# A change to a kernel

A Trainium2 kernel in Tile. Each change is traced through the code before it is run; then its result is given, and at the end why.

## The inputs

From the reference program:

~~~python
D_MODEL = 2048
BATCH = 1
SEQ = 256
DEPTH = 1
SSM_EXPAND = 2
D_INNER = SSM_EXPAND * D_MODEL
SSM_HEAD_DIM = 64
SSM_HEADS = D_INNER // SSM_HEAD_DIM
SSM_GROUPS = 8
SSM_HEADS_PER_GROUP = SSM_HEADS // SSM_GROUPS
SSM_STATE = 128
SSM_CONV = 4
SSM_CHUNK = 256
D_XBC = D_INNER + 2 * SSM_GROUPS * SSM_STATE
ATTN_HEAD_DIM = 128
ATTN_HEADS = D_MODEL // ATTN_HEAD_DIM
D_ATTN = ATTN_HEADS * ATTN_HEAD_DIM
MOBA_BLOCK = 256
MOBA_TOPK = 3
MOBA_QCHUNK = 32
REL_BUCKETS = 32
REL_MAX_DIST = 128
D_FF = 5632
FFN_CONV = 3
EPS = 1e-6
IN_SPLITS = (D_INNER, D_XBC, SSM_HEADS, D_ATTN, D_ATTN, D_ATTN, 2 * D_MODEL)
D_IN_PROJ = sum(IN_SPLITS)
kernel_name = "hybrid_ssd_moba_convffn"
_drawn_inputs = setup_inputs
def setup_inputs(seed: int = 0) -> dict:
    key = jax.random.key(seed)
    ks = jax.random.split(key, 24)
    f32 = jnp.float32
    def nrm(k, shape, scale):
        return jax.random.normal(k, shape, f32) * scale
    dt0 = jnp.exp(jax.random.uniform(ks[5], (DEPTH, SSM_HEADS), f32, math.log(1e-3), math.log(1e-1)))
    return {
        "x": nrm(ks[0], (BATCH, SEQ, D_MODEL), 1.0),
        "attn_norm_w": 1.0 + nrm(ks[1], (DEPTH, D_MODEL), 0.02),
        "w_in": nrm(ks[2], (DEPTH, D_MODEL, D_IN_PROJ), D_MODEL ** -0.5),
        "b_gate": nrm(ks[3], (DEPTH, 2 * D_MODEL), 0.02),
        "ssm_conv_w": nrm(ks[4], (DEPTH, SSM_CONV, D_XBC), SSM_CONV ** -0.5),
        "ssm_conv_b": nrm(ks[6], (DEPTH, D_XBC), 0.02),
        "ssm_dt_bias": dt0 + jnp.log(-jnp.expm1(-dt0)),
        "ssm_a_log": jnp.log(jax.random.uniform(ks[7], (DEPTH, SSM_HEADS), f32, 1.0, 16.0)),
        "ssm_d": 1.0 + nrm(ks[8], (DEPTH, SSM_HEADS), 0.1),
        "ssm_norm_w": 1.0 + nrm(ks[9], (DEPTH, D_INNER), 0.02),
        "q_norm_w": 1.0 + nrm(ks[10], (DEPTH, ATTN_HEAD_DIM), 0.02),
        "k_norm_w": 1.0 + nrm(ks[11], (DEPTH, ATTN_HEAD_DIM), 0.02),
        "rel_bias": nrm(ks[12], (REL_BUCKETS, ATTN_HEADS), 0.5),
        "w_ssm_out": nrm(ks[13], (DEPTH, D_INNER, D_MODEL), D_INNER ** -0.5),
        "w_attn_out": nrm(ks[14], (DEPTH, D_ATTN, D_MODEL), D_ATTN ** -0.5),
        "w_out": nrm(ks[15], (DEPTH, D_MODEL, D_MODEL), D_MODEL ** -0.5),
        "ffn_norm_w": 1.0 + nrm(ks[16], (DEPTH, D_MODEL), 0.02),
        "w_up": nrm(ks[17], (DEPTH, D_MODEL, 2 * D_FF), D_MODEL ** -0.5),
        "ffn_conv_w": nrm(ks[18], (DEPTH, FFN_CONV, 2 * D_FF), FFN_CONV ** -0.5),
        "ffn_conv_b": nrm(ks[19], (DEPTH, 2 * D_FF), 0.02),
        "w_down": nrm(ks[20], (DEPTH, D_FF, D_MODEL), D_FF ** -0.5),
    }
def setup_inputs(seed=0):
    import zlib
    import numpy as np
    out = dict(_drawn_inputs(seed))
    spreads = {}
    factors = {'attn_norm_w': 3.18,
     'b_gate': 8.0,
     'ssm_conv_b': 3.889,
     'ssm_norm_w': 5.463,
     'q_norm_w': 8.0,
     'k_norm_w': 8.0,
     'ffn_norm_w': 4.356,
     'ffn_conv_b': 4.303,
     'ssm_d': 42.442}
    for name, (base, spread) in spreads.items():
        noise = np.random.default_rng([zlib.crc32(name.encode()), seed]).standard_normal(out[name].shape)
        drawn = base * np.exp(spread * noise) if base else spread * noise
        out[name] = __import__('jax').numpy.asarray(drawn.astype(out[name].dtype))
    for name, factor in factors.items():
        out[name] = (out[name] * factor).astype(out[name].dtype)
    return out
~~~

## The kernel

This version passes the check below. Parts that the changes do not touch are left out, as marked.

~~~python
import math
import numpy as np
import concourse.bass as bass
import concourse.tile as tile
from concourse import mybir
F32 = mybir.dt.float32
F32R = mybir.dt.float32r
AF = mybir.ActivationFunctionType
ALU = mybir.AluOpType
AX = mybir.AxisListType
MUL, ADD, SUB, MAX, MIN = ALU.mult, ALU.add, ALU.subtract, ALU.max, ALU.min
DM, T, DI, G, NS, H, HD, DFF = 2048, 256, 4096, 8, 128, 16, 128, 5632
KT = DM // 128
DXBC = DI + 2 * G * NS
NFF = DFF // 128
EPS = 1e-6
LN_EXP = "natural_log_exp_and_others"
NEG = -1.0e30
REL_BUCKETS, REL_MAX_DIST = 32, 128
_SMALL = {}
def _small_layout():
    off = 0
    for name, n in (("attn_w", 16), ("ffn_w", 16), ("conv_w", 192), ("conv_b", 48),
                    ("ssm_norm", 32), ("ssm_d", 32), ("qn", 1), ("kn", 1), ("dt_bias", 1), ("a_log", 1),
                    ("fconv_w", 264), ("fconv_b", 88), ("zero", 4), ("ident", 128), ("tri", 128)):
        _SMALL[name] = (off, n)
        off += n
    return off
NSMALL = _small_layout()
# ... lines 30 to 43 left out
def _cm(w, c0, n):
    k = w.shape[0] // 128
    v = w[:, c0:c0 + n * 128].reshape(k, 128, n, 128).transpose(2, 1, 0, 3)
    return np.ascontiguousarray(v).reshape(n, 128, k * 128)
def _tm(w, c0, n):
    m = w.shape[0] // 512
    v = w[:, c0:c0 + n * 512].reshape(m, 4, 128, n, 256, 2).transpose(3, 0, 2, 1, 5, 4)
    return np.ascontiguousarray(v).reshape(n, m, 128, 2048)
def _col(v):
    return v.reshape(-1, 128).T
def host_layout(a):
# ... lines 55 to 60 left out
    z, xs = _cm(w_in, zo, 32), _cm(w_in, xo, 32)
# ... lines 62 to 64 left out
    wq, wk = [_cm(w_in, o, 16).reshape(8, 2, 128, 2048) for o in (qo, ko)]
# ... lines 66 to 70 left out
    parts = {
# ... lines 72 to 76 left out
        "dt_bias": np.tile(np.asarray(a["ssm_dt_bias"])[0], 2)[:, None],
        "a_log": np.tile(np.asarray(a["ssm_a_log"])[0], 2)[:, None],
# ... lines 79 to 81 left out
    small = np.concatenate([parts[n] for n in _SMALL], axis=1)
    assert small.shape == (128, NSMALL)
    rel = np.concatenate([np.asarray(a["rel_bias"]), np.full((1, H), NEG, np.float32)], axis=0)
    return {
        "xT": np.ascontiguousarray(x.T.reshape(16, 128, T).transpose(1, 0, 2)),
        "x0": np.ascontiguousarray(np.concatenate([_col(np.asarray(a["attn_norm_w"])[0]), x.T[:128]], axis=1)),
        "small": np.ascontiguousarray(small),
        "rel": np.ascontiguousarray(rel), "onehot": _onehot(),
        "wv": _tm(w_in, vo, 4),
        "wqk": np.ascontiguousarray(np.concatenate([wq, wk], axis=1)),
        "wga": _tm(w_in, go + DM, 4), "wgs": _tm(w_in, go, 4),
        "bg": np.ascontiguousarray(np.asarray(a["b_gate"])[0].reshape(2, 4, 512)),
# ... lines 94 to 99 left out
    }
def mix(x):
    return x.rearrange("p (a b) -> p b a", a=2)
def mixed(ps):
    return ps.rearrange("p (b a) -> p b a", a=2)
def unmix(ps):
    return ps.rearrange("p (b a) -> p a b", a=2)
def halves(x):
    return x.rearrange("p (a b) -> p a b", a=2)
class Spread:
    def __init__(self):
        self.work = []
    def add(self, gen, units, first=False):
        self.work.insert(0 if first else len(self.work), [list_steps(gen), units])
    def tick(self):
        for w in self.work:
            n = -(-len(w[0]) // max(w[1], 1))
            for f in w[0][:n]:
                for g in (f if isinstance(f, list) else [f]):
                    g()
            w[0] = w[0][n:]
            w[1] -= 1
        self.work = [w for w in self.work if w[0]]
    def flush(self):
        while self.work:
            for w in self.work:
                w[1] = 1
            self.tick()
def list_steps(steps):
    return list(steps)
def build(nc, d, out):
    with tile.TileContext(nc) as tc:
        _body(tc, nc, d, out)
def _body(tc, nc, d, out):
    V, S, PE = nc.vector, nc.scalar, nc.tensor
    import contextlib
    ctx = contextlib.ExitStack()
    base = ctx.enter_context(tc.tile_pool(name="base", bufs=1))
    dram = ctx.enter_context(tc.tile_pool(name="dram", bufs=1, space=bass.MemoryType.DRAM))
    psum = ctx.enter_context(tc.tile_pool(name="psum", bufs=4, space=bass.MemoryType.PSUM))
    last_hi, last_lo = [None], [None]
    def unit(src, n=2048, before=None):
        raw = base.tile([128, 2048], F32, name="wraw", bufs=3)
        if before is None:
            nc.sync.dma_start(raw[:, :n], src)
        parts = []
        for c in range(2):
            hi = base.tile([128, 1024], F32R, name="whi", bufs=3)
            lo = base.tile([128, 1024], F32R, name="wlo", bufs=3)
            if before is None:
                s = slice(c * n // 2, (c + 1) * n // 2)
                last_hi[0] = S.activation(hi[:, :n // 2], raw[:, s], AF.Copy)
                last_lo[0] = V.tensor_tensor(lo[:, :n // 2], raw[:, s], hi[:, :n // 2].bitcast(F32), op=SUB)
            else:
                split_with_x(raw, src, hi, lo, c, before)
            parts.append((hi, lo))
        return parts
    def split_with_x(raw, src, hi, lo, c, before):
        for i in range(2):
            s = slice((2 * c + i) * 512, (2 * c + i + 1) * 512)
            nc.sync.dma_start(raw[:, s], src[:, s])
            first = contextlib.nullcontext()
            if last_hi[0] is None:
                first = tc.issue_after(V.tensor_copy(hi[:, 0:512], raw[:, s]).ins)
            with after_hi(), first:
                xa, xv = before(2 * c + i)
            h = hi[:, i * 512:(i + 1) * 512]
            if last_hi[0] is None:
                last_hi[0] = xa
            else:
                with tc.issue_after(xa.ins):
                    last_hi[0] = S.activation(h, raw[:, s], AF.Copy)
            with tc.issue_after(xv.ins):
                V.tensor_tensor(lo[:, i * 512:(i + 1) * 512], raw[:, s], h.bitcast(F32), op=SUB)
    def after_hi():
        return tc.issue_after(last_hi[0].ins) if last_hi[0] is not None else contextlib.nullcontext()
    def after_lo():
        return tc.issue_after(last_lo[0].ins)
    def mm_tile():
        return psum.tile([128, 512], F32, name="mm", bufs=4)
    def c_tile():
        return psum.tile([128, 512], F32, name="cc", bufs=4)
    def cm_chunk(ps, part, x2, k0, nk, first, last, apart=0):
        hi, lo = part
        for ks in [range(nk - apart)] + [range(nk - apart, nk)] * (apart > 0):
            for k in ks:
                PE.matmul(ps.rearrange("p (h b a) -> p h b a", h=2, a=2), hi[:, k * 128:(k + 1) * 128],
                          x2[:, :, k0 + k].rearrange("p h (a b) -> p h b a", a=2), start=first and k == 0, stop=False)
            for k in ks:
                PE.matmul(mixed(ps[:, :T]), lo[:, k * 128:(k + 1) * 128], mix(x2[:, 0, k0 + k]), start=False,
                          stop=last and k == nk - 1)
    def cm_unit(src, x2, apart=0):
        parts = unit(src)
        ps = mm_tile()
        for c in range(2):
            cm_chunk(ps, parts[c], x2, 8 * c, 8, c == 0, c == 1, apart * c)
        return ps
    def mm3(ps, ah, al, bh, bl, first=True, last=True):
        PE.matmul(ps, ah, bh, start=first, stop=False)
        PE.matmul(ps, ah, bl, start=False, stop=False)
        PE.matmul(ps, al, bh, start=False, stop=last)
    small = base.tile([128, NSMALL], F32, name="small")
    base.tile([128, KT], F32, name="pada")
    rx = base.tile([128, 4], F32, name="rx")
    xe = base.tile([128, 8], F32, name="xe")
    base.tile([128, 262], F32, name="pad0")
    xs_slot = lambda name: base.tile([128, 8192], F32, name=name, tag="s32", bufs=3)
    def r32(name):
        t = base.tile([128, 2, 16, T], F32R, name=name, tag="s32", bufs=3)
        return t, t[:, 0], t[:, 1]
    hp2, hph, hpl = r32("hp")
    xt_full = xs_slot("xt")
    xt = xt_full[:, :16 * T].rearrange("p (k t) -> p k t", t=T)
    sq = xt_full[:, 16 * T:].rearrange("p (k t) -> p k t", t=T)
    attn = contextlib.ExitStack()
    ap = attn.enter_context(tc.tile_pool(name="attn", bufs=1))
    x0 = ap.tile([128, KT + T + 16], F32, name="xw")
    aw = x0[:, 0:KT]
    S.dma_start(x0[:, 0:KT + T], d["x0"])
    S.preload_act_table_set(LN_EXP)
    def sm(name, i=0, n=1, rows=slice(0, 128)):
        o, _ = _SMALL[name]
        return small[rows, o + i:o + i + n]
    ident = sm("ident", 0, 128)
    ones = base.tile([128, 128], F32, name="ones")
    onesr = base.tile([128, 128], F32R, name="onesr")
    V.memset(onesr.bitcast(F32), 1.0)
    V.memset(ones, 1.0)
    def warm_up(n):
        ps = c_tile()
        for _ in range(n):
            PE.matmul(ps.rearrange("p (a c) -> p a c", c=128), onesr, onesr[:, None, :].to_broadcast([128, 4, 128]),
                      start=True, stop=True)
    warm_up(9)
    def all_sum(pool, v, out, name, **kw):
        sum_out(sum_split(pool, v, name, **kw), out)
    def sum_split(pool, v, name, **kw):
        t = pool.tile([128, 2, T], F32R, name=name, **kw)
        S.activation(t[:, 0], v, AF.Copy)
        V.tensor_tensor(t[:, 1], v, t[:, 0].bitcast(F32), op=SUB)
        return t
    def sum_out(t, out):
        ps = c_tile()
        PE.matmul(ps.rearrange("p (a t) -> p a t", t=T), onesr, t, start=True, stop=True)
        S.activation(out, ps[:, T:], AF.Copy)
        V.tensor_tensor(out, ps[:, :T], out, op=ADD)
    def hp_split(k):
        x = xt[:, k] if k else x0[:, KT:KT + T]
        a = S.activation(hph[:, k], x, AF.Copy, scale=aw[:, k:k + 1])
        return a, V.scalar_tensor_tensor(hpl[:, k], x, aw[:, k:k + 1], hph[:, k].bitcast(F32), op0=MUL, op1=SUB)
    last_rsq = [None]
    def rsq(pool, v, shape, name, bufs=1):
        return rsq_in(v, pool.tile(shape, F32, name=name + "_l", bufs=bufs),
                      pool.tile(shape, F32, name=name + "_r", bufs=bufs))
    def rsq_in(v, l, r):
        S.activation(l, v, AF.Ln)
        last_rsq[0] = S.activation(r, l, AF.Exp, scale=-0.5)
        V.tensor_tensor(l, r, r, op=MUL)
        V.scalar_tensor_tensor(l, l, -0.5, v, op0=MUL, op1=MUL)
        V.scalar_tensor_tensor(r, l, 1.5, r, op0=ADD, op1=MUL)
        return r
    rb = base.tile([128, T], F32, name="rb")
    base.tile([128, 16], F32, name="pad1")
    def x_squares(part):
        cs = range(2 * part, 2 * part + 2)
        for c in cs:
            S.activation(sq[:, 4 * c:4 * c + 4], xt[:, 4 * c:4 * c + 4], AF.Square)
        for c in cs:
            if c:
                V.tensor_tensor(sq[:, 0:4], sq[:, 0:4], sq[:, 4 * c:4 * c + 4], op=ADD)
        if part == 0:
            return
        V.tensor_tensor(sq[:, 0:2], sq[:, 0:2], sq[:, 2:4], op=ADD)
        V.tensor_tensor(sq[:, 0], sq[:, 0], sq[:, 1], op=ADD)
    def x_stats(pool):
        pc = c_tile()
        for i, ts in enumerate([slice(0, 128), slice(128, 256), slice(0, 256, 2), slice(1, 256, 2)]):
            PE.matmul(pc[:, i:i + 1], sq[:, 0, ts], ones[:, 0:1], start=True, stop=True)
        vb = pool.tile([128, T], F32, name="xvb")
        all_sum(pool, sq[:, 0], vb, "xsp")
        v = pool.tile([128, 4], F32, name="xv")
        V.tensor_scalar(v, pc[:, 0:4], 1.0 / DM, EPS, op0=MUL, op1=ADD)
        V.tensor_copy(rx, rsq(pool, v, [128, 4], "xc"))
        V.tensor_scalar(vb, vb, 1.0 / DM, EPS, op0=MUL, op1=ADD)
        V.tensor_reduce(xe, vb.rearrange("p (b i) -> p b i", i=32), axis=AX.X, op=MAX, apply_transpose=True)
        V.tensor_scalar(xe, xe, HD * EPS, None, op0=MUL)
        V.tensor_copy(rb, rsq(pool, vb, [128, T], "xb"))
    kscale = ap.tile([128, 1], F32, name="kscale")
    brow = dram.tile([H, 384], F32, name="brow")
    sel = ap.tile([128, 4, 32], F32R, name="sel")
    def bias_rows():
        rel = ap.tile([REL_BUCKETS + 1, H], F32, name="rel")
        oh = ap.tile([REL_BUCKETS + 1, 384], F32, name="oh")
        nc.sync.dma_start(rel, d["rel"])
        nc.sync.dma_start(oh, d["onehot"])
        ap.tile([128, 16], F32, name="pad4c")
        ohr = ap.tile([REL_BUCKETS + 1, 384], F32R, name="ohr")
        rels = ap.tile([REL_BUCKETS + 1, 2, H], F32R, name="rels")
        V.tensor_copy(ohr, oh)
        S.activation(rels[:, 0], rel, AF.Copy)
        V.tensor_tensor(rels[:, 1], rel, rels[:, 0].bitcast(F32), op=SUB)
        pb = c_tile()
        PE.matmul(pb[:H, :384], rels[:, 0], ohr, start=True, stop=False)
        PE.matmul(pb[:H, :384], rels[:, 1], ohr, start=False, stop=True)
        rows = ap.tile([H, 384], F32, name="brows")
        V.tensor_copy(rows, pb[:H, :384])
        nc.gpsimd.dma_start(brow, rows)
    def qk_constants():
        V.tensor_scalar(kscale, sm("kn"), HD ** 0.5, None, op0=MUL)
        same = ap.tile([128, 32], F32, name="same")
        V.tensor_reduce(same, ident.rearrange("p (b i) -> p i b", i=32), axis=AX.X, op=ADD)
        V.tensor_copy(sel, same[:, None, :].to_broadcast([128, 4, 32]))
    vt, vh, vl = None, None, None
    def plain(tt):
        return slice(tt * 128, (tt + 1) * 128)
    def parity(tt):
        return slice(tt, T, 2)
    def tm_chunk(pst, part, x2, k0, first, last, rows=plain):
        hi, lo = part
        for k in range(2):
            wh = hi[:, k * 512:(k + 1) * 512]
            for x in range(2):
                for tt in range(2):
                    PE.matmul(mixed(pst[tt]), x2[:, x, k0 + k, rows(tt)], mix(wh), start=first and k == x == 0,
                              stop=False)
        for tt in range(2):
            for k in range(2):
                wl = lo[:, k * 512:(k + 1) * 512]
                PE.matmul(mixed(pst[tt]), x2[:, 0, k0 + k, rows(tt)], mix(wl), start=False, stop=last and k == 1)
    def tm_block(srcs, x2, nu, rows, after):
        pst = None
        for u in range(nu):
            parts = unit(srcs[u])
            pst = pst or [mm_tile() for _ in range(2)]
            for c in range(2):
                tm_chunk(pst, parts[c], x2, u * 4 + c * 2, u == 0 and c == 0, u == nu - 1 and c == 1, rows)
            if u < nu - 1:
                after()
        return pst
    def tm_units(srcs, after_unit, before=None, mid=None):
        pst = None
        for u in range(4):
            parts = unit(srcs[u], before=before and (lambda c, u=u: before(4 * u + c)))
            if pst is None:
                pst = [mm_tile() for _ in range(2)]
            for c in range(2):
                tm_chunk(pst, parts[c], hp2, u * 4 + c * 2, u == 0 and c == 0, u == 3 and c == 1)
                if mid and u == 2 and c == 0:
                    mid()
            after_unit(u)
        return pst
    vt = base.tile([128, 2, 2, DM], F32R, name="vt", tag="s32", bufs=3)
    vh, vl = vt[:, 0], vt[:, 1]
    def evac(cb, pst):
        cs = slice(cb * 512, (cb + 1) * 512)
        for tt in range(2):
            S.activation(vh[:, tt, cs], pst[tt], AF.Copy, scale=rx[:, tt:tt + 1])
            V.scalar_tensor_tensor(vl[:, tt, cs], pst[tt], rx[:, tt:tt + 1], vh[:, tt, cs].bitcast(F32),
                                   op0=MUL, op1=SUB)
    for cb in range(3):
        def before(k):
            if k == 0:
                nc.sync.dma_start(xt[:, 1:3], d["xT"][:, 1:3])
            elif k % 2 == 0 and k < 14:
                nc.sync.dma_start(xt[:, k + 1:k + 3], d["xT"][:, k + 1:k + 3])
            elif k == 14:
                nc.sync.dma_start(xt[:, 15], d["xT"][:, 15])
            elif k == 15:
                nc.sync.dma_start(xt[:, 0:1], d["xT"][:, 0:1])
            return hp_split(k)
        def after(u, cb=cb):
            if cb == 1 and u < 2:
                with after_hi():
                    x_squares(u)
            if cb == 1 and u == 2:
                nc.sync.dma_start(small, d["small"])
            if cb == 0 and u == 3:
                bias_rows()
            if cb == 2 and u == 0:
                qk_constants()
        pst = tm_units(d["wv"][cb], after, before if cb == 0 else None, (lambda: x_stats(ap)) if cb == 1 else None)
        if cb == 0:
            evac0 = pst
            continue
        if cb == 1:
            evac(0, evac0)
        evac(cb, pst)
    ot2, oh_, ol_ = r32("ot")
    ap.tile([128, 8], F32, name="pad3")
    pts = [ap.tile([128, 2, 384], F32R, name=f"pt{i}") for i in range(2)]
    last_exp, last_low = [None], [None]
    def attn_pair(j):
        st = {}
        def evac(key, h, ps):
            if h == 0:
                st["n" + key] = ap.tile([128, 2, T], F32, name="n" + key, bufs=2)
                st["s" + key] = ap.tile([128, 2, T], F32, name="sq", bufs=2)
            n = st["n" + key][:, h]
            S.activation(halves(n), unmix(ps[:, T:]), AF.Copy)
            V.tensor_tensor(halves(n), unmix(ps[:, :T]), halves(n), op=ADD)
            S.activation(st["s" + key][:, h], n, AF.Square)
            S.activation(n, n, AF.Copy, scale=sm("qn") if key == "q" else kscale)
        def sums(key):
            def f():
                if key == "q":
                    st["p"] = ap.tile([128, 2, 16], F32, name="part", bufs=2)
                V.tensor_reduce(st["p"][:, int(key == "k")], st["s" + key].rearrange("p h (b i) -> p (h b) i", i=32),
                                axis=AX.X, op=ADD, apply_transpose=True)
            return f
        def split_sums():
            t2 = ap.tile([128, 2, 32], F32R, name="part2", bufs=2)
            p = st["p"].rearrange("p a b -> p (a b)")
            S.activation(t2[:, 0], p, AF.Copy)
            V.tensor_tensor(t2[:, 1], p, t2[:, 0].bitcast(F32), op=SUB)
            st["t"] = t2
        def norm_sum():
            st["ps"] = c_tile()
            PE.matmul(st["ps"][:, 0:64], sel.rearrange("p a b -> p (a b)"),
                      st["t"].rearrange("p a b -> p (a b)"), start=True, stop=True)
        def norm():
            ps = st["ps"]
            v = ap.tile([128, 4, 8], F32, name="nv", bufs=2)
# ... lines 422 to 425 left out
            E = V if j in (0, 7) else nc.gpsimd
            for i, key in enumerate("qk"):
                w = ap.tile([128, 2, T], F32, name="rw", bufs=2)
# ... lines 429 to 433 left out
        def split(key):
            def f():
                n = st["n" + key]
                t = ap.tile([128, 2, 2, T], F32R, name=key + "hl", bufs=1)
                with after_hi():
                    S.activation(t[:, 0], n, AF.Copy)
                E = V if key == "k" or j in (0, 7) else nc.gpsimd
                E.tensor_tensor(t[:, 1], n, t[:, 0].bitcast(F32), op=SUB)
                st[key] = t
            return f
        def load_bias():
            st["b"] = ap.tile([128, 2, 256], F32, name="bias", bufs=1)
            src = bass.AP(tensor=brow.tensor, offset=brow.offset + 2 * j * 384,
                          ap=[[1, 128], [384, 2], [1, 256]])
            nc.gpsimd.dma_start(st["b"], src)
            b = st["b"]
            st["b"] = bass.AP(tensor=b.tensor, offset=b.offset + 255, ap=[list(b.ap[0]), list(b.ap[1]), [-1, 256]])
        def scores(h):
            def f():
# ... lines 453 to 459 left out
                p = ap.tile([128, 384], F32, name="p", bufs=2)
                mx = ap.tile([128, 2], F32, name="mx", bufs=2)
# ... lines 462 to 468 left out
        def soft(h):
            def f():
                p, mx = st["p", h], st["mx", h]
                sums = ap.tile([128, 2], F32, name="sums", bufs=2)
                S.activation(p[:, 0:128], p[:, 0:128], AF.Exp, bias=mx[:, 0:1], accum_out=sums[:, 0:1])
                last_exp[0] = S.activation(p[:, 128:384], p[:, 128:384], AF.Exp, bias=mx[:, 1:2],
                                           accum_out=sums[:, 1:2])
                V.reciprocal(sums, sums)
                V.tensor_scalar(p[:, 0:128], p[:, 0:128], sums[:, 0:1], None, op0=MUL)
                V.tensor_scalar(p[:, 128:384], p[:, 128:384], sums[:, 1:2], None, op0=MUL)
            return f
        def ptr(h):
            def f():
                p = st["p", h]
                ps = c_tile()
                PE.transpose(ps[:, 0:128], p[:, 256:384], ident)
                PE.transpose(ps[:, 128:256], p[:, 0:128], ident)
                PE.transpose(ps[:, 256:384], p[:, 128:256], ident)
                t = pts[h]
                S.activation(t[:, 0], ps[:, 0:384], AF.Copy)
                V.tensor_tensor(t[:, 1], ps[:, 0:384], t[:, 0].bitcast(F32), op=SUB)
            return f
        def pv(h):
            def f():
                if h == 0:
                    st["o"] = ap.tile([128, 2, T], F32, name="osum", bufs=1)
                t = pts[h]
                hc = slice((2 * j + h) * 128, (2 * j + h + 1) * 128)
                o = st["o"]
                po = c_tile().rearrange("p (a t) -> p a t", t=T)
                PE.matmul(po, vh[:, 0, hc], t[:, :, 128:384], start=True, stop=False)
                PE.matmul(po[:, :, 128:], vh[:, 1, hc], t[:, :, 0:128], start=False, stop=False)
                PE.matmul(po[:, :, 128:], vl[:, 1, hc], t[:, :, 0:128], start=False, stop=False)
                PE.matmul(po[:, 0], vl[:, 0, hc], t[:, 0, 128:384], start=False, stop=True)
                S.activation(o[:, h], po[:, 1], AF.Copy)
                V.tensor_tensor(o[:, h], po[:, 0], o[:, h], op=ADD)
                if h == 1:
                    S.activation(oh_[:, 2 * j:2 * j + 2], o, AF.Copy)
                    last_low[0] = nc.gpsimd.tensor_tensor(ol_[:, 2 * j:2 * j + 2], o, oh_[:, 2 * j:2 * j + 2].bitcast(F32), op=SUB)
            return f
        for i in range(4):
            key = "qk"[i // 2]
            evac(key, i % 2, cm_unit(d["wqk"][j, i], hp2))
            if i == 1:
                sp.add([[sums("q"), load_bias]], 1)
            if i == 3:
                sp.add([[sums("k"), split_sums], [], [norm_sum, norm], [], split("q"), split("k")], 6, first=True)
                values = [[]] * 4 * (j == 5) + ([[pv(0)], [pv(1)]] if j == 7 else [[pv(0), pv(1)]])
                steps = [[], [], [], [], [], [scores(0), scores(1), soft(0), soft(1)], [], [ptr(0), ptr(1)], []] + values
                sp.add(steps, len(steps))
            sp.tick()
    sp = Spread()
    tick = lambda u: sp.tick()
    order = contextlib.ExitStack()
    order.enter_context(tc.manual_schedule(engines={nc.tensor.engine}))
    for j in range(8):
        if j == 6:
            evac(3, tm_units(d["wv"][3], tick))
        attn_pair(j)
    ma = [[dram.tile([128, 512], F32, name=f"ma{cb}{tt}") for tt in range(2)] for cb in range(4)]
    gs = [[dram.tile([128, 512], F32, name=f"gs{cb}{tt}") for tt in range(2)] for cb in range(2)]
    tick = lambda: sp.tick()
    def bias_into(g, branch, cb):
        b = d["bg"]
        with tc.issue_after(last_low[0].ins):
            nc.gpsimd.dma_start(g, bass.AP(tensor=b.tensor, offset=b.offset + (4 * branch + cb) * 512,
                                           ap=[[0, 128], [1, 512]]))
        return g
    def ring_tile():
        return base.tile([128, 2, T], F32, name="g", bufs=3).rearrange("p a t -> p (a t)")
    def gate_evac(g, ps, tt):
        V.scalar_tensor_tensor(g, ps, rx[:, 2 + tt:3 + tt], g, op0=MUL, op1=ADD)
    def gate_sigmoid(g):
        with tc.issue_after(last_exp[0].ins):
            S.activation(g, g, AF.Sigmoid)
    mid = contextlib.ExitStack()
    ga = {(0, tt): bias_into(ring_tile(), 1, 0) for tt in range(2)}
    ga[1, 0] = bias_into(ring_tile(), 1, 1)
    pst = tm_block(d["wga"][0], hp2, 4, parity, tick)
    for tt in range(2):
        gate_evac(ga[0, tt], pst[tt], tt)
    sp.tick()
    seen = [0]
    def values_tick():
        seen[0] += 1
        if seen[0] < 3:
            sp.tick()
        if seen[0] == 2:
            sp.tick()
        if seen[0] == 3:
            sp.flush()
    pst1 = tm_block(d["wga"][1], hp2, 4, parity, values_tick)
    gate_evac(ga[1, 0], pst1[0], 0)
    order.close()
    attn.close()
    hnt, hnh, hnl = r32("hn")
    xb = mid.enter_context(tc.tile_pool(name="xb", bufs=1))
    def hn_steps():
        xr = {}
        def load(c):
            def f():
                xr[c] = xb.tile([128, 4, T], F32, name="xr", bufs=2)
                nc.gpsimd.dma_start(xr[c], d["xT"][:, 4 * c:4 * c + 4])
            return f
        def scale(c, i):
            def f():
                x = xr[c]
                with after_lo():
                    for k in (2 * i, 2 * i + 1):
                        V.scalar_tensor_tensor(x[:, k], x[:, k], sm("attn_w", 4 * c + k), rb, op0=MUL, op1=MUL)
            return f
        def split(c):
            def f():
                x = xr.pop(c)
                ks = slice(4 * c, 4 * c + 4)
                xe_ = x.rearrange("p k (b a) -> p k a b", a=2)
                h4, l4 = [t[:, ks].rearrange("p k (a b) -> p k a b", a=2) for t in (hnh, hnl)]
                with after_hi():
                    S.activation(h4, xe_, AF.Copy)
                with after_lo():
                    V.tensor_tensor(l4, xe_, h4.bitcast(F32), op=SUB)
            return f
# ... lines 591 to 594 left out
    def gate_tile(cb, tt):
        return bias_into(xb.tile([128, 512], F32, name="ga", bufs=2) if cb % 2 and tt else ring_tile(), 1, cb)
# ... lines 597 to 611 left out
        pst = tm_block(d["wao"][i], ot2, 4, parity, tick)
        for tt in range(2):
# ... lines 614 to 620 left out
    sd = ssd.enter_context(tc.tile_pool(name="ssd", bufs=1))
    slotA = xs_slot("slotA")
    yacc = slotA[:, :KT * T].rearrange("p (a c) -> p a c", c=DM)
    pre = [slotA[:, KT * T:KT * T + 10 * T].rearrange("p (k t) -> p k t", t=T),
           sd.tile([128, 10, T], F32, name="pre1")]
    yt = base.tile([128, 2, 2, 8, T], F32R, name="yt", tag="s32", bufs=3)
# ... lines 627 to 630 left out
    acs = dram.tile([64, T], F32, name="acs")
    na = sd.tile([128, 1], F32, name="na")
    def dt_unit():
        raw = base.tile([128, 2048], F32, name="wraw", bufs=3)
# ... lines 635 to 637 left out
        for c in range(2):
            w = base.tile([128, 1024], F32R, name="whi", bufs=3).rearrange("p (k a c) -> p k a c", a=2, c=64)
# ... lines 640 to 647 left out
    def dt_steps(ps):
        w = sd.tile([128, 3, T], F32, name="dtw", tag="m", bufs=2)[0:64]
        v, e, s = w[:, 0], w[:, 1], w[:, 2]
        q = sd.tile([128, T], F32, name="dtq", tag="xf", bufs=2)[0:64]
# ... lines 652 to 654 left out
        V.tensor_tensor(e, e, v, op=MIN)
# ... lines 656 to 658 left out
        V.tensor_scalar(s, e, 2.0, None, op0=ADD)
        V.reciprocal(s, s)
        V.tensor_tensor(e, e, s, op=MUL)
        V.tensor_tensor(s, e, e, op=MUL)
# ... lines 663 to 665 left out
        V.scalar_tensor_tensor(q, q, 1.0, e, op0=ADD, op1=MUL)
        V.tensor_scalar(q, q, 2.0, None, op0=MUL)
        V.scalar_tensor_tensor(v, v, 0.0, q, op0=MAX, op1=ADD)
# ... lines 669 to 673 left out
    def dt_cols():
        pc = c_tile()
        for tt in range(2):
            PE.transpose(pc[:, tt * 128:(tt + 1) * 128], comb[:, tt * 128:(tt + 1) * 128], ident)
        V.tensor_copy(acol, pc[:, 0:256].rearrange("p (a b) -> p a b", b=128))
    def group_units(g):
        pr = pre[g % 2]
        for i in range(10):
            ps = cm_unit(d["wssd"][g, i], hnt)
            acc = pr[:, i]
            u = acc if i < 4 else base.tile([128, 2, T], F32, name="g", bufs=3)[:, 0]
# ... lines 685 to 697 left out
    def core_steps(g):
# ... lines 699 to 701 left out
        def silu():
            last = S.activation(pr, pr, AF.Silu)
            with tc.issue_after(last.ins):
                S.preload_act_table_set(LN_EXP)
            bh = sd.tile([128, 2, T + 16], F32R, name="bch")[:, :, :T]
            bl = sd.tile([128, 2, T + 16], F32R, name="bcl")[:, :, :T]
            S.activation(bh, pr[:, 8:10], AF.Copy)
            V.tensor_tensor(bl, pr[:, 8:10], bh.bitcast(F32), op=SUB)
            st["b"] = (bh, bl)
            st["x"] = sd.tile([128, 2, 4, 4, 64], F32R, name="xx")
        def bc():
            bh, bl = st["b"]
            ps = c_tile()
            for s in range(2):
                ss = slice(s * 128, (s + 1) * 128)
                mm3(ps[:, s * 256:(s + 1) * 256], bh[:, 0, ss], bl[:, 0, ss], bh[:, 1], bl[:, 1])
            cb = sd.tile([128, 384], F32, name="cb")
            V.tensor_tensor(cb[:, 0:128], ps[:, 0:128], sm("tri", 0, 128), op=MUL)
            V.tensor_copy(cb[:, 128:256], ps[:, 128:256])
            V.tensor_tensor(cb[:, 256:384], ps[:, 384:512], sm("tri", 0, 128), op=MUL)
            st["cb"] = cb
        def xtr(s):
            def f():
                ps = c_tile()
                for i in range(4):
                    PE.transpose(ps[:, i * 128:(i + 1) * 128], pr[:, 4 + i, s * 128:(s + 1) * 128], ident)
                xf = sd.tile([128, 8, 64], F32, name="xf", bufs=2)
                dtc = acol[:, s, 64 + 8 * g:72 + 8 * g]
                V.tensor_tensor(xf, ps.rearrange("p (h c) -> p h c", c=64),
                                dtc[:, :, None].to_broadcast([128, 8, 64]), op=MUL)
                xff = xf.rearrange("p (a b) c -> p a b c", b=2)
                hi, lo = st["x"][:, s, :, 0:4:3], st["x"][:, s, :, 1:3]
                S.activation(hi, xff, AF.Copy)
                V.tensor_tensor(lo, xff, hi.bitcast(F32), op=SUB)
            return f
        def load_a(p):
            ab = sd.tile([128, 2, T], F32, name="ab", bufs=2)
            h0 = 8 * g + 2 * p
            nc.gpsimd.dma_start(ab, bass.AP(tensor=acs.tensor, offset=acs.offset + h0 * T,
                                            ap=[[0, 128], [T, 2], [1, T]]))
            st["ab", p] = ab
        def dec(p):
            def f():
# ... lines 745 to 750 left out
                m = sd.tile([128, 2, 384], F32, name="m", bufs=2)
# ... lines 752 to 756 left out
                V.tensor_tensor(m, m, st["cb"][:, None].to_broadcast([128, 2, 384]), op=MUL)
                if g == 0 and p == 0:
                    sd.tile([128, 16], F32, name="pad2")
                mhl = sd.tile([128, 2, 2, 384], F32R, name="mhl", bufs=2)
# ... lines 761 to 764 left out
        def ydot(p):
            def f():
                m = st.pop(("m", p))
                t2 = base.tile([128, T, 2], F32, name="g", bufs=3)
# ... lines 769 to 786 left out
        def norm1():
            sqt, sq2 = [sd.tile([128, 2, T], F32, name=f"sqt{i}", tag="xf", bufs=2) for i in range(2)]
            with after_hi() if g == 0 else contextlib.nullcontext():
                S.activation(sqt, yz[:, 0:2], AF.Square)
                S.activation(sq2, yz[:, 2:4], AF.Square)
            V.tensor_tensor(sqt, sqt, sq2, op=ADD)
            V.tensor_tensor(sqt[:, 0], sqt[:, 0], sqt[:, 1], op=ADD)
            st["sq"] = sum_split(sd, sqt[:, 0], "nsp", tag="cb")
        def norm1b():
            w = sd.tile([128, 3, T], F32, name="nw", tag="m", bufs=2)
            sum_out(st["sq"], w[:, 0])
            V.tensor_scalar(w[:, 0], w[:, 0], 1.0 / 512, EPS, op0=MUL, op1=ADD)
            st["r"] = rsq_in(w[:, 0], w[:, 1], w[:, 2])
        def norm2():
            r = st["r"]
            for i in range(4):
                V.scalar_tensor_tensor(yz[:, i], yz[:, i], sm("ssm_norm", 4 * g + i), r, op0=MUL, op1=MUL)
            o = 4 * (g % 2)
            b = (g // 2) % 2
            yh = yt[:, b, 0, o:o + 4]
            S.activation(yh, yz, AF.Copy)
            V.tensor_tensor(yt[:, b, 1, o:o + 4], yz, yh.bitcast(F32), op=SUB)
        steps = [[dt_cols, silu] if g == 0 else silu, [xtr(0), xtr(1)] + [bc] * (g > 0), [bc] * (g == 0) + [dec(0)], dec(1), ydot(0), dec(2), ydot(1), dec(3), ydot(2)]
        return steps + ([[ydot(3), norm1], [], norm1b, norm2] if g == G - 1 else [ydot(3), norm1, [], norm1b, norm2])
    def out_block(q, cb):
        return tm_block(d["wso"][q, cb], yt[:, q % 2], 2, parity, tick)
    def acc_done(q, cb, pst):
        for tt in range(2):
            y = yacc[:, tt, cb * 512:(cb + 1) * 512]
            if q == 0:
                S.activation(y, pst[tt], AF.Copy)
            else:
                V.tensor_tensor(y, pst[tt], y, op=ADD)
    late = pre[0].rearrange("p k t -> p (k t)")
    def gate_ssm(cb):
        o = cb * 1024
        gt = [bias_into((slotA if cb < 2 else late)[:, o % 2048 + tt * 512:o % 2048 + (tt + 1) * 512], 0, cb)
              for tt in range(2)]
        pst = tm_block(d["wgs"][cb], hnt, 4, plain, tick)
        for tt in range(2):
            V.tensor_tensor(gt[tt], pst[tt], gt[tt], op=ADD)
            if cb < 2:
                nc.gpsimd.dma_start(gs[cb][tt], gt[tt])
        sp.tick()
# ... lines 831 to 836 left out
        for cb in gates.get(step, []):
# ... lines 838 to 850 left out
    early = sd.tile([128, 4, 512], F32, name="early", tag="xx")
    for cb in range(2):
        for tt in range(2):
            nc.gpsimd.dma_start(early[:, 2 * cb + tt], gs[cb][tt])
    def merge_part(cb, tt):
        if cb == 3:
            return ring_tile()
        return sd.tile([128, 768] if cb != 1 else [128, 512], F32, name="mg", tag="xf" if cb == 1 else "m",
                       bufs=2)[:, 0:512]
    def gate_of(cb, tt):
        return late[:, (cb - 2) * 1024 + tt * 512:(cb - 2) * 1024 + (tt + 1) * 512] if cb > 1 else early[:, 2 * cb + tt]
# ... lines 862 to 865 left out
        for tt in range(2):
# ... lines 867 to 870 left out
        pst = block()
        for tt in range(2):
# ... lines 873 to 885 left out
    def turn(cb, a):
        for b in range(2):
            ps = c_tile()
            for i in range(2):
                for tt in range(2):
                    c = (2 * b + i) * 128
                    PE.transpose(ps[:, (2 * i + tt) * 128:(2 * i + tt + 1) * 128], a[tt][:, c:c + 128], ident)
            os_ = slice(4 * cb + 2 * b, 4 * cb + 2 * b + 2)
            y = ps.rearrange("p (o t) -> p o t", t=T)
            S.activation(mh_[:, os_], y, AF.Copy)
            V.tensor_tensor(ml_[:, os_], y, mh_[:, os_].bitcast(F32), op=SUB)
    merged = None
    for cb in range(4):
# ... lines 899 to 903 left out
    fp = fctx.enter_context(tc.tile_pool(name="ffn", bufs=1))
    x1 = fp.tile([128, KT, T], F32, name="x1")
# ... lines 906 to 908 left out
    ssum = fp.tile([128, T], F32, name="ssum")
    def out_products():
        parts = [unit(d["wout"][o]) for o in range(2)]
        pss = [mm_tile() for _ in range(2)]
        for k0, nk in ((0, 8), (8, 4), (12, 4)):
            if k0 == 12:
                last_turn()
            for o in range(2):
                part = [p[:, k0 % 8 * 128:] for p in parts[o][k0 // 8]]
                cm_chunk(pss[o], part, mt2, k0, nk, k0 == 0, k0 == 12)
        for o in range(KT):
            yield o, pss[o] if o < 2 else cm_unit(d["wout"][o], mt2)
    for o, ps in out_products():
# ... lines 922 to 928 left out
        else:
            t = fp.tile([128, T], F32, name="sqx", bufs=2)
            S.activation(t, x1[:, o], AF.Square)
            V.tensor_tensor(ssum, ssum, t, op=ADD)
    fp.tile([128, 8], F32, name="pad5")
    ssp = sum_split(fp, ssum, "ssp")
    frl, fr = [fp.tile([128, T], F32, name=f"fr{i}") for i in range(2)]
    xo = fp.tile([128, 2, DM], F32, name="xo")
    def turn_steps():
        w = fp.tile([128, 4, T], F32, name="xq")
        wq = w.rearrange("p k (s j c) -> p k s j c", j=4, c=32)
        def turn(q):
            with after_lo():
                for i in range(0, 4, 2):
                    V.transpose(w[:, i:i + 2].rearrange("p k t -> p (k t)"),
                                x1[:, 4 * q + i:4 * q + i + 2].rearrange("p k t -> p (k t)"))
        def move(q, i, j):
            xq = xo[32 * j:32 * j + 32, :, 512 * q:512 * q + 512].rearrange("p s (k i c) -> p k s i c", i=4, c=32)
            with after_hi():
                S.activation(xq[:, :, :, i], wq[32 * i:32 * i + 32, :, :, j], AF.Copy)
# ... lines 949 to 953 left out
    def ffn_norm():
        sum_out(ssp, ssum)
        V.tensor_scalar(ssum, ssum, 1.0 / DM, EPS, op0=MUL, op1=ADD)
        rsq_in(ssum, frl, fr)
# ... lines 958 to 960 left out
    def up(th):
# ... lines 962 to 965 left out
        else:
            at = base.tile([128, 2, 16, T], F32R, name=f"a{th}", tag="s32", bufs=3)
        for i in range(n):
            cv = []
            for half in range(2):
# ... lines 971 to 982 left out
                u = fp.tile([128, T], F32, name="u", bufs=2)
# ... lines 984 to 986 left out
                c = fp.tile([128, T], F32, name=f"c{half}", bufs=2)
# ... lines 988 to 999 left out
    def down(th):
        at = acts[th]
        nu = thirds[th][1] // 4
        for cb in range(4):
            final = th == 2 and cb == 3
            pst = tm_block(d[wd[th]][cb], at, nu - final, plain, lambda: None)
            for tt in range(2):
                cs = slice(cb * 512, (cb + 1) * 512)
                V.tensor_tensor(xo[:, tt, cs], pst[tt], xo[:, tt, cs], op=ADD)
                if th == 2 and not final:
                    S.dma_start(out[tt][:, cs], xo[:, tt, cs])
    def last_unit():
        parts = unit(d["wd2"][3, 2])
        for tt, c0, n, qs in ((0, 0, 512, [S]), (1, 0, 256, [nc.sync]), (1, 256, 256, [S, nc.sync])):
# ... lines 1014 to 1035 left out
OUT_SHAPE = (2, 128, DM)
def make(arrays):
    import concourse.bacc as bacc
    nc = bacc.Bacc("TRN2", target_bir_lowering=False, num_devices=1)
    d = {n: nc.dram_tensor(n, a.shape, F32, kind="ExternalInput").ap() for n, a in arrays.items()}
    out = nc.dram_tensor("out", OUT_SHAPE, F32, kind="ExternalOutput").ap()
    build(nc, d, out)
    return nc
def kernel(**inputs):
    from concourse.bass_utils import run_bass_kernel_spmd as run
    arrays = host_layout(inputs)
    nc = make(arrays)
    r = run(nc, [arrays], core_ids=[0])
    o = r.results[0]["out"]
    return np.ascontiguousarray(o.reshape(T, DM))[None]
~~~

## The check

Each version is built for the chip and then run in the instruction-level simulator with its race detector on. The run must end, and the outputs must be finite and agree with the reference within bounds. A version can fail by a data race, a semaphore race, a deadlock, NaN or inf, wrong values, a read of memory that it has not written, or a refusal by the build. The simulator fills memory that was never written with NaN and refuses most reads of bytes that still belong to an earlier tile. Tile gives a tile its slot at its first write; tiles of one tag take their slots in the order in which the code first writes them, while other ready work may be reordered; a deadlock over slots is found when the kernel is built. The race detector takes semaphore waits and drains, with what follows from them, as order. Queue order serves between TensorE's matmuls and transposes, except in the row-tile case below; on another engine it does not order a compute instruction's write after an earlier compute instruction's read, whatever the distance. It also counts as data races, when nothing orders them, two engines on one PSUM bank and 32-partition quadrant, reads included; two matmuls from different row tiles of one tiling mode into one bank and quadrant; and two Pool instructions in which different Q7 cores both read or both write the same 16 partitions, the cores being counted from each operand's start partition. A wait on an engine's compute instruction covers its earlier compute instructions. Most reads of SBUF or PSUM bytes last written under another tensor's name are refused, padding included.

## Change 1, to the kernel above

~~~diff
--- before.py
+++ after.py
@@ -138,39 +138,19 @@
     dram = ctx.enter_context(tc.tile_pool(name="dram", bufs=1, space=bass.MemoryType.DRAM))
     psum = ctx.enter_context(tc.tile_pool(name="psum", bufs=4, space=bass.MemoryType.PSUM))
     last_hi, last_lo = [None], [None]
-    def unit(src, n=2048, before=None):
+    def unit(src):
         raw = base.tile([128, 2048], F32, name="wraw", bufs=3)
-        if before is None:
-            nc.sync.dma_start(raw[:, :n], src)
+        nc.sync.dma_start(raw, src)
         parts = []
         for c in range(2):
-            hi = base.tile([128, 1024], F32R, name="whi", bufs=3)
-            lo = base.tile([128, 1024], F32R, name="wlo", bufs=3)
-            if before is None:
-                s = slice(c * n // 2, (c + 1) * n // 2)
-                last_hi[0] = S.activation(hi[:, :n // 2], raw[:, s], AF.Copy)
-                last_lo[0] = V.tensor_tensor(lo[:, :n // 2], raw[:, s], hi[:, :n // 2].bitcast(F32), op=SUB)
-            else:
-                split_with_x(raw, src, hi, lo, c, before)
+            hi, lo = weight_parts()
+            s = slice(c * 1024, (c + 1) * 1024)
+            last_hi[0] = S.activation(hi, raw[:, s], AF.Copy)
+            last_lo[0] = V.tensor_tensor(lo, raw[:, s], hi.bitcast(F32), op=SUB)
             parts.append((hi, lo))
         return parts
-    def split_with_x(raw, src, hi, lo, c, before):
-        for i in range(2):
-            s = slice((2 * c + i) * 512, (2 * c + i + 1) * 512)
-            nc.sync.dma_start(raw[:, s], src[:, s])
-            first = contextlib.nullcontext()
-            if last_hi[0] is None:
-                first = tc.issue_after(V.tensor_copy(hi[:, 0:512], raw[:, s]).ins)
-            with after_hi(), first:
-                xa, xv = before(2 * c + i)
-            h = hi[:, i * 512:(i + 1) * 512]
-            if last_hi[0] is None:
-                last_hi[0] = xa
-            else:
-                with tc.issue_after(xa.ins):
-                    last_hi[0] = S.activation(h, raw[:, s], AF.Copy)
-            with tc.issue_after(xv.ins):
-                V.tensor_tensor(lo[:, i * 512:(i + 1) * 512], raw[:, s], h.bitcast(F32), op=SUB)
+    def weight_parts():
+        return [base.tile([128, 1024], F32R, name=name, bufs=3) for name in ("whi", "wlo")]
     def after_hi():
         return tc.issue_after(last_hi[0].ins) if last_hi[0] is not None else contextlib.nullcontext()
     def after_lo():
@@ -326,28 +306,47 @@
             for k in range(2):
                 wl = lo[:, k * 512:(k + 1) * 512]
                 PE.matmul(mixed(pst[tt]), x2[:, 0, k0 + k, rows(tt)], mix(wl), start=False, stop=last and k == 1)
-    def tm_block(srcs, x2, nu, rows, after):
+    def tm_block(srcs, x2, nu, rows, after, tile=mm_tile):
         pst = None
         for u in range(nu):
             parts = unit(srcs[u])
-            pst = pst or [mm_tile() for _ in range(2)]
+            pst = pst or [tile() for _ in range(2)]
             for c in range(2):
                 tm_chunk(pst, parts[c], x2, u * 4 + c * 2, u == 0 and c == 0, u == nu - 1 and c == 1, rows)
             if u < nu - 1:
                 after()
         return pst
-    def tm_units(srcs, after_unit, before=None, mid=None):
-        pst = None
-        for u in range(4):
-            parts = unit(srcs[u], before=before and (lambda c, u=u: before(4 * u + c)))
-            if pst is None:
-                pst = [mm_tile() for _ in range(2)]
-            for c in range(2):
-                tm_chunk(pst, parts[c], hp2, u * 4 + c * 2, u == 0 and c == 0, u == 3 and c == 1)
-                if mid and u == 2 and c == 0:
-                    mid()
-            after_unit(u)
-        return pst
+    def first_blocks(srcs, x_loads):
+        psts = [[mm_tile() for _ in range(2)] for _ in range(2)]
+        for k in range(16):
+            if k % 2 == 0:
+                raw = base.tile([128, 2048], F32, name="wraw", bufs=3)
+            hi, lo = weight_parts()
+            for cb in range(2):
+                s, h = [slice((o + cb) * 512, (o + cb + 1) * 512) for o in (k % 2 * 2, 0)]
+                nc.sync.dma_start(raw[:, s], srcs[cb][k // 4][:, k % 4 * 512:k % 4 * 512 + 512])
+                if cb == 0:
+                    x_loads(k)
+                    copied = contextlib.nullcontext()
+                    if k == 0:
+                        copied = tc.issue_after(V.tensor_copy(hi[:, 0:512], raw[:, 0:512]).ins)
+                    with after_hi(), copied, after_lo() if k else contextlib.nullcontext():
+                        last_hi[0], last_lo[0] = hp_split(k)
+                if k or cb:
+                    with after_hi():
+                        last_hi[0] = S.activation(hi[:, h], raw[:, s], AF.Copy)
+                with after_lo():
+                    last_lo[0] = V.tensor_tensor(lo[:, h], raw[:, s], hi[:, h].bitcast(F32), op=SUB)
+            for w, x in ((0, 0), (0, 1), (1, 0)):
+                for cb in range(2):
+                    wk = mix((hi, lo)[w][:, cb * 512:(cb + 1) * 512])
+                    for tt in range(2):
+                        PE.matmul(mixed(psts[cb][tt]), hp2[:, x, k, plain(tt)], wk, start=k == w == x == 0,
+                                  stop=k == 15 and w == 1)
+            if k in (9, 15):
+                with after_hi():
+                    x_squares(k // 10)
+        return psts
     vt = base.tile([128, 2, 2, DM], F32R, name="vt", tag="s32", bufs=3)
     vh, vl = vt[:, 0], vt[:, 1]
     def evac(cb, pst):
@@ -356,34 +355,17 @@
             S.activation(vh[:, tt, cs], pst[tt], AF.Copy, scale=rx[:, tt:tt + 1])
             V.scalar_tensor_tensor(vl[:, tt, cs], pst[tt], rx[:, tt:tt + 1], vh[:, tt, cs].bitcast(F32),
                                    op0=MUL, op1=SUB)
-    for cb in range(3):
-        def before(k):
-            if k == 0:
-                nc.sync.dma_start(xt[:, 1:3], d["xT"][:, 1:3])
-            elif k % 2 == 0 and k < 14:
-                nc.sync.dma_start(xt[:, k + 1:k + 3], d["xT"][:, k + 1:k + 3])
-            elif k == 14:
-                nc.sync.dma_start(xt[:, 15], d["xT"][:, 15])
-            elif k == 15:
-                nc.sync.dma_start(xt[:, 0:1], d["xT"][:, 0:1])
-            return hp_split(k)
-        def after(u, cb=cb):
-            if cb == 1 and u < 2:
-                with after_hi():
-                    x_squares(u)
-            if cb == 1 and u == 2:
-                nc.sync.dma_start(small, d["small"])
-            if cb == 0 and u == 3:
-                bias_rows()
-            if cb == 2 and u == 0:
-                qk_constants()
-        pst = tm_units(d["wv"][cb], after, before if cb == 0 else None, (lambda: x_stats(ap)) if cb == 1 else None)
-        if cb == 0:
-            evac0 = pst
-            continue
-        if cb == 1:
-            evac(0, evac0)
-        evac(cb, pst)
+    def x_loads(k):
+        if k % 2 == 0 and k < 14:
+            nc.sync.dma_start(xt[:, k + 1:k + 3], d["xT"][:, k + 1:k + 3])
+        elif k == 14:
+            nc.sync.dma_start(xt[:, 15], d["xT"][:, 15])
+            nc.sync.dma_start(xt[:, 0], d["xT"][:, 0])
+    psts = first_blocks(d["wv"], x_loads)
+    nc.sync.dma_start(small, d["small"])
+    bias_rows()
+    seams = iter([lambda: x_stats(ap), qk_constants, lambda: [evac(cb, psts[cb]) for cb in range(2)]])
+    evac(2, tm_block(d["wv"][2], hp2, 4, plain, lambda: next(seams)(), tile=c_tile))
     ot2, oh_, ol_ = r32("ot")
     ap.tile([128, 8], F32, name="pad3")
     pts = [ap.tile([128, 2, 384], F32R, name=f"pt{i}") for i in range(2)]
@@ -518,12 +500,12 @@
                 sp.add(steps, len(steps))
             sp.tick()
     sp = Spread()
-    tick = lambda u: sp.tick()
     order = contextlib.ExitStack()
     order.enter_context(tc.manual_schedule(engines={nc.tensor.engine}))
     for j in range(8):
         if j == 6:
-            evac(3, tm_units(d["wv"][3], tick))
+            evac(3, tm_block(d["wv"][3], hp2, 4, plain, lambda: sp.tick()))
+            sp.tick()
         attn_pair(j)
     ma = [[dram.tile([128, 512], F32, name=f"ma{cb}{tt}") for tt in range(2)] for cb in range(4)]
     gs = [[dram.tile([128, 512], F32, name=f"gs{cb}{tt}") for tt in range(2)] for cb in range(2)]
~~~

### Trace

1. The diff, hunk by hunk.
 - `unit` loses `n` and `before`, and always loads a whole `wraw` tile. `split_with_x` goes, and `weight_parts` allocates one `whi` and one `wlo` (3 buffers each).
 - `tm_block` gains `tile=mm_tile`.
 - `tm_units` goes. `first_blocks` replaces it for value blocks 0 and 1: four `mm` tiles, sixteen k trips, `wraw`/`whi`/`wlo`, `hp2`, and `x_squares` at k = 9 and 15.
 - The `for cb in range(3)` loop goes. `x_loads` brings `xt` in, then come the `small` load, `bias_rows`, and block 2 on `cc` tiles with three seams (`x_stats`, `qk_constants`, two `evac`).
 - At j == 6, `tm_block` plus one `sp.tick()` replace `tm_units(..., tick)`.

2. `unit`. `raw` is [128, 2048] and `src` a full unit. The halves are `slice(c * 1024, (c + 1) * 1024)`, giving 0:1024 and 1024:2048. `hi` is fully written by ScalarE before `hi.bitcast(F32)` is read by VectorE. Every printed call passes only the source: `cm_unit`, `tm_block`, `out_products`, `last_unit`. Lines of `dt_unit` are partly left out, but its printed start allocates its own `wraw`. Nothing fails here.

3. Weight indices in `first_blocks`.
 - k = 0: a new `raw`; cb 0 uses `s` = 0:512 and `h` = 0:512, cb 1 uses 512:1024 for both. The source is `srcs[cb][0][:, 0:512]`.
 - k = 1: same `raw`; `s` = 1024:1536 and 1536:2048, `h` = 0:512 and 512:1024, source columns 512:1024.
 - k = 9: `s` = 1024:1536 and 1536:2048, source `srcs[cb][2][:, 512:1024]`.
 - k = 15: source `srcs[cb][3][:, 1536:2048]`.
 `_tm` lays unit m as four 512-column slices, one per row group of 128, so slice k % 4 of unit k // 4 is row group k. The indices agree with `hp2[:, x, k, ...]`.

4. Is each `hi` half written before its read? At k = 0, cb 0, `if k or cb` is false, but `V.tensor_copy(hi[:, 0:512], raw[:, 0:512])` writes that half as float32r. All other halves are written by `S.activation(hi[:, h], raw[:, s], AF.Copy)`. `lo[:, h]` follows from `raw` and `hi` each time. All six matmul operand slices per trip are therefore written.

5. Contexts at k = 0. `after_hi()` returns a null context because `last_hi[0]` is None, and `after_lo()` is skipped by `if k`. `hp_split(0)` reads `x0[:, KT:KT + T]` and `aw`, both in the ScalarE DMA of `d["x0"]`, and returns two instructions that fill `last_hi` and `last_lo`. Later trips find both set. This closes.

6. PSUM in `first_blocks`. Four `mm` tiles take four banks. For each tile the first matmul has `start` true only at k = w = x = 0 and covers all 512 columns through `mixed`. Each tile is its own bank, so one start cannot clear another group's bits; the Trainium skill's PSUM page ties that clearing to the bank and written quadrants. `stop` falls at k = 15, w = 1. The products are hi·hi, hi·lo and lo·hi, the same three as `tm_chunk`.

7. `cc` slots. `warm_up` takes one, `bias_rows` one (released after `V.tensor_copy(rows, ...)`), block 2 takes two and holds them, and `x_stats` needs `pc` and the tile in `sum_out`. The `warm_up` slot is free after its matmuls and the `bias_rows` slot after the copy, so `pc` and the sum tile have slots. `mm` has no new allocation until both `evac` calls in the third seam, and `attn_pair` begins after those. No slot cycle appears.

8. Seams. `tm_block` with nu = 4 calls `after` at u = 0, 1, 2, and the iterator holds three entries. `x_stats` writes `rx` before the `evac` calls read it. `qk_constants` reads `sm("kn")` and `ident`, and `nc.sync.dma_start(small, d["small"])` is written ahead of it. This closes.

9. `x_loads` against `hp_split`. k = 0 loads `xt[:, 1:3]`, k = 2 loads 3:5, k = 8 loads 9:11, k = 12 loads 13:15, k = 14 loads 15 and then `nc.sync.dma_start(xt[:, 0], d["xT"][:, 0])`. `hp_split(k)` for k ≥ 1 reads `xt[:, k]`, already loaded; at k = 0 it uses `x0`. These reads are covered, and `xt[:, 0]` arrives only in trip 14.

10. Does `x_squares` at k = 9 read only loaded slices? `k // 10` is 0, so `cs` is range(0, 2). Its first instruction, c = 0, is `S.activation(sq[:, 4 * c:4 * c + 4], xt[:, 4 * c:4 * c + 4], AF.Square)`, which reads `xt[:, 0:4]`. Slices 1, 2 and 3 were loaded at k = 0 and k = 2. Slice 0 has no write before this point: `hp_split(0)` reads `x0` and copies nothing into `xt`, and `sq` is the other half of `xt_full`, from `16 * T` on. The only write of `xt[:, 0]` is five trips later.

11. Could the later DMA be moved ahead? Tile records dependencies in code order, so the DMA at k = 14 is a write after this read and must wait for it. Could the bytes have been written under an earlier tile? `hp` and `xt` are the first two tiles of tag `s32` with three slots, so the slot is fresh. The removed code called `x_squares(0)` in block 1, after its `before(15)` had loaded `xt[:, 0:1]`; that ordering has gone.

12. Consequence. The 256 columns of `xt[:, 0]` hold the simulator's NaN fill when squared. `V.tensor_tensor(sq[:, 0:4], sq[:, 0:4], ...)` keeps them, the folds put them into `sq[:, 0]`, and `x_stats` passes them into `rx`, `xe` and `rb`, which scale everything. The second call at k = 15 has c = 2 and 3 and never recomputes slice 0.

13. The j == 6 change. `tm_units` ticked after u = 0 to 3; `tm_block` ticks at u = 0, 1, 2 and the added `sp.tick()` makes four. It falls after `evac(3, ...)` instead of before it. The scheduled steps use `cc` tiles while the evacuation reads `mm` tiles, so no new slot conflict shows.

14. Weighing. Weight indices, PSUM groups, slots and seams close. The read of `xt[:, 0:4]` at k = 9, before any write of `xt[:, 0]`, happens on every schedule. The forecast is a failure by a read of never-written memory, with NaN as its symptom further on.

Verdict before the run: it reads memory that it has not written, or goes out of bounds (chance of passing: 3 in 100).

### Result

The version read memory that it had not written, or went out of bounds.

~~~text
RuntimeError: Attempt to read data for sbuf tensor xt_69 (id: 10) accessed memory that's partially uninitialized
~~~

## Trying a fix

Step 10 found this fault. The message's `xt_69` is `xt_full`, whose slice `xt[:, 0]` `x_squares(0)` reads at k = 9, while `x_loads` loads it at k = 14. A repair must write that slice before trip 9; loading it at k = 8 keeps the early squares.

~~~diff
--- before.py
+++ after.py
@@ -361,4 +361,5 @@
         elif k == 14:
             nc.sync.dma_start(xt[:, 15], d["xT"][:, 15])
+        if k == 8:
             nc.sync.dma_start(xt[:, 0], d["xT"][:, 0])
     psts = first_blocks(d["wv"], x_loads)
~~~

At k = 8 the load of slice 0 precedes `x_squares(0)` in code order, so the squares wait for it; slices 1 to 7 are loaded by then, and 8 to 15 before `x_squares(1)`. The number of DMAs and the space stay equal. The remaining risk is a fault hidden after this read: block 2 and `x_stats` together need all four `cc` slots, but earlier holders release theirs. A pass is likely. Chance of passing: 88 in 100.

The patched version passed the check.

The run confirms the cure: with `xt[:, 0]` loaded at k = 8 the whole check passes, though the patched version was not run on a chip. The added order is the one that the read needs, and the early squares stay. "A repair must write that slice before trip 9" is false: `x_squares` stands at the end of that trip, so a load in `x_loads(9)` would serve too, as would a later first square.

## Why change 1 failed

The check refuses most reads of unwritten bytes, this one included, and Tile's dependencies follow code order, so a load written after the read cannot feed it. In the kernel before the change, `before(15)` loaded `xt[:, 0:1]` during block 0, and `x_squares(0)` ran in block 1.

A chip would be harmed too (not run): stale bytes would enter the sum and then `rx`, `xe` and `rb`.

The trace in hindsight. The forecast before the first run was right. Step 10 decided it, and step 11 ruled out both a reordered DMA and earlier bytes in the slot.

Step 12 is loose: "which scale everything" goes too far. `hp_split` scales by `aw` alone, and `rx`, `xe` and `rb` enter only later, for instance in `evac` and `gate_evac`. The counts recompute: k // 10 is 0 at 9 and 1 at 15, and four ticks remain at j == 6.

The failing run stopped at the read, so the NaN that step 12 carries onward, and that step 14 names as the symptom further on, never appeared. That build did finish, which bears out step 7's finding of no slot cycle. The PSUM and seam findings of steps 6 and 8 had to wait for the patched version, whose pass agrees with them and with step 13. Step 2 leaned on partly left-out lines of `dt_unit` and said so.

To carry over. When a reader of a whole slice range is moved earlier in a load loop, list for each slice the trip that writes it, above all a slice that other code takes from a separate copy such as `x0`.
